# A change to a kernel

A Trainium2 kernel in raw Bass. Each change is traced through the code before it is run; then its result is given, and at the end why.

## The inputs

From the reference program:

~~~python
D_MODEL = 2048
BATCH = 1
SEQ = 512
DEPTH = 1
CHUNK = 64
Q_BLOCK = 128
N_MIXERS = 3
N_HEADS = 4
HEAD_DIM = 256
ATTN_WIDTH = N_HEADS * HEAD_DIM
DIFF_QK_DIM = HEAD_DIM // 2
D_FF = -(-8 * D_MODEL // (3 * 256)) * 256
RMS_EPS = 1e-6
DIFF_EPS = 1e-5
ALIBI_MAX_EXP = 8.0
HI = lax.Precision.HIGHEST
kernel_name = "chunk_causal_hybrid_fox_stickbreak_diffattn"
_drawn_inputs = setup_inputs
def setup_inputs(seed: int = 0) -> dict:
    key = jax.random.key(seed)
    keys = jax.random.split(key, 20)
    D, H, A = D_MODEL, N_HEADS, ATTN_WIDTH
    n_fox = len(range(0, DEPTH, N_MIXERS))
    n_sb = len(range(1, DEPTH, N_MIXERS))
    n_diff = len(range(2, DEPTH, N_MIXERS))
    def nrm(i, shape, scale):
        return jax.random.normal(keys[i], shape, jnp.float32) * scale
    return {
        "x": nrm(0, (BATCH, SEQ, D), 1.0),
        "norm_mix": 1.0 + nrm(1, (DEPTH, D), 0.02),
        "fox_w_in": nrm(2, (n_fox, D, 3 * A + H), D ** -0.5),
        "fox_b_f": 2.0 + nrm(3, (n_fox, H), 0.5),
        "fox_w_out": nrm(4, (n_fox, A, D), A ** -0.5),
        "sb_w_in": nrm(5, (n_sb, D, 3 * A), D ** -0.5),
        "sb_w_out": nrm(6, (n_sb, A, D), A ** -0.5),
        "diff_w_in": nrm(7, (n_diff, D, 3 * A), D ** -0.5),
        "diff_lambda_q1": nrm(8, (n_diff, DIFF_QK_DIM), 0.1),
        "diff_lambda_k1": nrm(9, (n_diff, DIFF_QK_DIM), 0.1),
        "diff_lambda_q2": nrm(10, (n_diff, DIFF_QK_DIM), 0.1),
        "diff_lambda_k2": nrm(11, (n_diff, DIFF_QK_DIM), 0.1),
        "diff_subln": 1.0 + nrm(12, (n_diff, HEAD_DIM), 0.02),
        "diff_w_out": nrm(13, (n_diff, A, D), A ** -0.5),
        "norm_ffn": 1.0 + nrm(14, (DEPTH, D), 0.02),
        "ffn_w_gate_up": nrm(15, (DEPTH, D, 2 * D_FF), D ** -0.5),
        "ffn_w_down": nrm(16, (DEPTH, D_FF, D), D_FF ** -0.5),
        "final_norm": 1.0 + nrm(17, (D,), 0.02),
    }
def setup_inputs(seed=0):
    import zlib
    import numpy as np
    out = dict(_drawn_inputs(seed))
    spreads = {}
    factors = {'norm_mix': 4.331, 'norm_ffn': 4.0, 'final_norm': 2.822}
    for name, (base, spread) in spreads.items():
        noise = np.random.default_rng([zlib.crc32(name.encode()), seed]).standard_normal(out[name].shape)
        drawn = base * np.exp(spread * noise) if base else spread * noise
        out[name] = __import__('jax').numpy.asarray(drawn.astype(out[name].dtype))
    for name, factor in factors.items():
        out[name] = (out[name] * factor).astype(out[name].dtype)
    return out
~~~

## The kernel

This version passes the check below. Parts that the changes do not touch are left out, as marked.

~~~python
from contextlib import ExitStack
import concourse.bass as bass
from concourse import mybir
F32 = mybir.dt.float32
F32R = mybir.dt.float32r
ALU = mybir.AluOpType
ACT = mybir.ActivationFunctionType
AX = mybir.AxisListType.X
P = 128
SLAB = 2048
RAW = 3
RING = 2
BANK = 512
RMS_EPS = 1e-6
FLT_MAX = 3.4028234e38
QK, VV = 4, 2
PER_HEAD = QK + VV
PASSES = ((0, 0), (0, 1), (1, 0))
class At:
    def __init__(self, off, per=0, i=0):
        assert per % (RAW * RING) == 0
        self.off, self.per, self.i = off, per, i
        self.raw, self.ring = off % RAW, off % RING
    def count(self, more=0):
        return self.per * self.i + (self.off + more)
    def landed(self):
        return (16 * (self.per // RAW)) * self.i + 16 * (self.off // RAW + 1)
    def plus(self, j):
        return At(self.off + j, self.per, self.i)
HALF = 256
QK8 = 8
PART = 1024
G0_PARTS, G_PARTS = 26, 36
G0_PRODUCTS, G_PRODUCTS = 22, 32
G0_HIGHS, G_HIGHS = 18, 28
def counted(first, per, r, more):
    return more if r is None else per * r + (first + more)
class Unit:
    def __init__(self, r, u):
        self.r, self.u = r, u
        self.nth = u - 2 if r is None else u
        self.first = 4 + 7 * self.nth if r is None else 7 * u
    def part(self, e):
        return counted(G0_PARTS, G_PARTS, self.r, self.first + e + 1)
# ... lines 45 to 51 stand in the diff
        return counted(4, 8, self.r, 2 * self.nth + j)
    def silu(self, j):
        return 2 + 2 * self.nth + j if self.r is None else 8 * self.r + (6 + 2 * self.nth + j)
    def act(self):
        return counted(4, 4, self.r, self.u + 1)
LOADS_0 = {("B11", 2): (0, 1), ("B12", 2): (1, 1), ("B22", 2): (4, 2), ("B21", 2): (5, 2),
           ("B11", 3): (2, 2), ("B12", 3): (3, 2), ("B22", 3): (4, 3), ("B21", 3): (5, 3),
           ("gate", 0): (2, 1), ("gate", 1): (3, 1), ("up", 0): (4, 1), ("up", 1): (5, 1),
           ("down", 0): (1, 2), ("down", 1): (0, 2), ("down", 2): (4, 4), ("down", 3): (3, 3),
           ("down", 4): (5, 4), ("down", 5): (2, 3), ("down", 6): (4, 5), ("down", 7): (3, 4)}
LOADS = {("B11", 0): (0, 1), ("B12", 0): (1, 1), ("B22", 0): (4, 1), ("B21", 0): (5, 1),
         ("B11", 1): (2, 1), ("B12", 1): (3, 1), ("B22", 1): (4, 2), ("B21", 1): (5, 2),
         ("B11", 2): (0, 2), ("B12", 2): (1, 2), ("B22", 2): (4, 3), ("B21", 2): (5, 3),
         ("B11", 3): (2, 2), ("B12", 3): (3, 2), ("B22", 3): (4, 4), ("B21", 3): (5, 4),
         ("down", 0): (1, 3), ("down", 1): (0, 3), ("down", 2): (4, 5), ("down", 3): (3, 3),
         ("down", 4): (5, 5), ("down", 5): (2, 3), ("down", 6): (4, 6), ("down", 7): (3, 4)}
SLOT_LOADS_0 = (2, 2, 3, 4, 5, 4)
SLOT_LOADS = (3, 3, 3, 4, 6, 5)
def fox_layer(nc, x, norm_mix, w_in, b_f, w_out, norm_ffn, w_gu, w_down, norm_out, out):
    _, S, D = x.shape
    H = b_f.shape[1]
    A = w_out.shape[1]
    HD = A // H
    F = w_down.shape[1]
    NT, ND = S // P, D // P
    NH = HD // P
    NK = A // P
    NC = D // BANK
    OWN = (3, 2)
    G = 4
    GROUPS = F // P // G
    FFN = 3 * G
    SCALE = HD ** -0.5
    FIRST_WO = PER_HEAD * H
    FIRST_FFN = FIRST_WO + 2 * NC
    SLABS = FIRST_FFN + FFN * GROUPS
    TRI = NT * (NT + 1) // 2 * P
    assert S == BANK and ND * P == SLAB and NC == NT == G == 4 and NH == 2 and GROUPS * G * P == F
# ... lines 90 to 100 left out
    with ExitStack() as ctx:
        def sb(name, shape, dt=F32):
            return ctx.enter_context(nc.sbuf_tensor(name, shape, dt))
        def sem(name):
            return ctx.enter_context(nc.semaphore(name))
# ... lines 106 to 109 left out
        hT = [sb(f"hT_{n}", [P, ND, S], F32R) for n in ("hi", "lo")]
        split = [sb(f"split_{n}", [P, RING, SLAB], F32R) for n in ("hi", "lo")]
        raw = sb("raw", [P, RAW, SLAB])
        oT = [sb(f"oT_{n}", [P, NK, S], F32R) for n in ("hi", "lo")]
        with ExitStack() as later:
            def over(name, cols, dt=F32):
                return later.enter_context(nc.sbuf_tensor(name, [P, cols], dt))
            xres_flat = over("xres", NT * D)
            s3 = [over(f"s3_{n}", 4 * S, F32R) for n in ("hi", "lo")]
            qq = over("qq", 2 * HALF)
            cc = over("cc", S)
            ga = over("ga", S)
        with ExitStack() as later:
            over("under_gain", NT * D)
            gain = over("gain", D)
        with ExitStack() as later:
            over("under_sy", NT * D + 3 * S)
            sy = over("sy", S)
            over("under_sz", 3 * S)
            sz = over("sz", S)
        xres = xres_flat[:].rearrange("p (t d) -> p t d", d=D)
        qk = [[sb(f"{w}T_{n}", [P, NH, S], F32R) for n in ("hi", "lo")] for w in "qk"]
        v = [sb(f"v_{n}", [P, NT, HD], F32R) for n in ("hi", "lo")]
        pT = [sb(f"pT_{n}", [P, TRI], F32R) for n in ("hi", "lo")]
        vT = sb("vT", [P, NH, S])
        decay_h = sb("decay_h", [P, S], F32R)
        tmp = sb("tmp", [P, 4, BANK])
        decay_t = sb("decay_t", [P, S], F32R)
        decay_s = sb("decay_s", [P, S], F32R)
        bound = sb("bound", [P, P])
        wf = sb("wf", [P, ND, H])
        rows = sb("rows", [P, H, 4])
        row_of = sb("row_of", [P, 8])
        head_of = sb("head_of", [P, H])
        bf_all = sb("bf_all", [P, H])
        bf = sb("bf", [P, 1])
        negmax = sb("negmax", [P, NT])
        rowsum = sb("rowsum", [P, NT])
        rinv = sb("rinv", [P, NT])
# ... lines 149 to 154 stand in the diff
        rstd = sb("rstd", [P, NT])
        warm = f32(decay_s[:])
        ps = ctx.enter_context(nc.psum_tensor("ps", [P, 8, BANK], F32))
        PROJ = (0, 1)
        PVB = (2, 3)
        GATE = PVB[0]
        SC = (4, 5, 6, 7)
        YB = ((0, 1, 7, 4), (2, 3, 5, 6))
        GU = ((2, 3), (0, 1))
        def flat(t):
            return t[:, :, :].rearrange("p a b -> p (a b)")
        h_ffn = [flat(t).rearrange("p (h k t) -> p h k t", k=ND, t=HALF) for t in hT]
        def quarter(part, h, second):
            return flat(hT[part])[:, (2 * h + second) * SLAB:(2 * h + second + 1) * SLAB]
        aT = [quarter(part, 1, 0).rearrange("p (f s) -> p f s", s=S) for part in range(2)]
        A11, A12, A22, S1, S2, S3, S4 = (
            [quarter(part, 0, 0) for part in range(2)], [quarter(part, 0, 1) for part in range(2)],
            [quarter(part, 1, 1) for part in range(2)],
            [flat(oT[part])[:, 0:SLAB] for part in range(2)], [flat(oT[part])[:, SLAB:2 * SLAB] for part in range(2)],
            [s3[part][:, :] for part in range(2)], [split[part][:, 1, :] for part in range(2)])
        A21 = [quarter(part, 1, 0) for part in range(2)]
        SEVEN = ((A11, 0), (S1, 1), (S2, 0), (S4, 2), (S3, 0), (A12, 3), (A22, 0))
        def bank_of(u, which):
            return (PROJ + PVB)[(u + which) % 4]
        def slot(n):
            return flat(raw)[:, n * PART:(n + 1) * PART]
        def ring(part, n):
            return split[part][:, 0, (n % 2) * PART:(n % 2 + 1) * PART]
        def parts(r, more):
            return counted(G0_PARTS, G_PARTS, r, more)
        def products_done(r, more):
            return counted(G0_PRODUCTS, G_PRODUCTS, r, more)
        def highs(r, more):
            return counted(G0_HIGHS, G_HIGHS, r, more)
        def y_before(r):
            return NT * NC if r is None else NT * NC * r + 2 * NT * NC
        def n_unit_parts(r):
            return G0_HIGHS if r is None else G_HIGHS
        def place(r, name, i):
            return (LOADS_0 if r is None else LOADS)[name, i]
        def wait_loaded(eng, r, name, i):
            n, nth_load = place(r, name, i)
            eng.wait_ge(part_in[n], 16 * nth_load if r is None else (16 * SLOT_LOADS[n]) * r
                        + 16 * (SLOT_LOADS_0[n] + nth_load))
        def units(r):
            return [Unit(r, u) for u in range(2 if r is None else 0, G)]
# ... lines 201 to 213 left out
        var_step = sem("var_step")
        rstd_ready = sem("rstd_ready")
        h_ready = sem("h_ready")
        scaled = sem("scaled")
        h_pool = sem("h_pool")
        weighted = sem("weighted")
        out_act = sem("out_act")
        out_dve = sem("out_dve")
        h_turned = sem("h_turned")
        hT_hi = sem("hT_hi")
        hT_done = sem("hT_done")
        pad_hi = sem("pad_hi")
        pad_lo = sem("pad_lo")
        warmed = sem("warmed")
        f_done = sem("f_done")
        gate_v = sem("gate_v")
        gate_s = sem("gate_s")
        qk_hi = sem("qk_hi")
        qk_done = sem("qk_done")
        v_taken = sem("v_taken")
        decay_ready = sem("decay_ready")
        s_done = sem("s_done")
        masked = sem("masked")
        max_ready = sem("max_ready")
        exp_done = sem("exp_done")
        inv_ready = sem("inv_ready")
        p_ready = sem("p_ready")
        vt_done = sem("vt_done")
        v_hi = sem("v_hi")
        v_ready = sem("v_ready")
        pt_done = sem("pt_done")
        pt_hi = sem("pt_hi")
        pt_ready = sem("pt_ready")
        pv_done = sem("pv_done")
# ... lines 248 to 253 stand in the diff
        product = sem("product")
        s_sum = sem("s_sum")
        s_hi = sem("s_hi")
        s_lo = sem("s_lo")
        q_copied = sem("q_copied")
        combined = sem("combined")
        y_done = sem("y_done")
        added = sem("added")
        silu_done = sem("silu_done")
        a_done = sem("a_done")
        a_hi = sem("a_hi")
        a_ready = sem("a_ready")
        block = ctx.enter_context(nc.Block())
        def tmp_row(tb):
            return tmp[:, :, :].rearrange("p a b -> p (a b)")[:, p_at[tb]:p_at[tb] + (tb + 1) * P]
        def pad(part):
            return oT[0][:, part * 4:(part + 1) * 4, :].rearrange("p a b -> p (a b)").rearrange(
                "p (k n) -> p k n", n=P)
        def own_chunks(norm, tb, q):
            return NT * sum(OWN[:norm]) + OWN[norm] * tb + q + 1
        def shared_chunks(norm, tb, q):
            return NT * (norm * NC - sum(OWN[:norm])) + (NC - OWN[norm]) * tb + q - OWN[norm] + 1
        def wait_normalised(eng, norm, tb, q):
            if q < OWN[norm]:
                eng.wait_ge(h_ready, own_chunks(norm, tb, q))
            else:
                eng.wait_ge(h_pool, shared_chunks(norm, tb, q))
        DOWN = [(cb, tb) for cb in range(NC) for tb in range(NT)]
        LAST_DOWN = DOWN[:NT * (NC - 2)] + [(2, 0), (2, 1), (3, 0), (3, 1), (2, 2), (3, 2), (2, 3), (3, 3)]
        def nth(cb, tb, last=True):
            return (LAST_DOWN if last else DOWN).index((cb, tb)) + 1
        def down_bank(cb, tb, last):
            return (PROJ + PVB)[tb] if last and cb == NC - 1 else SC[tb]
        def finish_before(cb, tb, finish):
# ... lines 288 to 292 left out
        def squared(cb, tb):
            return NT + NT * NC + nth(cb, tb)
# ... lines 295 to 325 left out
        def _(sp):
            def load(at, view, source, first=False):
                if not first:
                    sp.wait_ge(lo_ready, at.count(1 - RAW))
                sp.dma_start(view, source).then_inc(raw_in[at.raw], 16)
# ... lines 331 to 339 left out
            for tb in range(NT):
                sp.dma_start(xres[:, tb, :], x_v[:, tb, :]).then_inc(x_in[tb], 16)
                if tb == 0:
                    sp.dma_start(gain[:], norm_mix.rearrange("a d -> (a d)").partition_broadcast(P)
                                 ).then_inc(gain_in, 16)
                if tb == 1:
                    with nc.allow_non_contiguous_dma(reason="the gate's four columns"):
                        sp.dma_start(wf[:], w_in_v[:, :, 3 * A:3 * A + H]).then_inc(wf_in, 16)
            sp.dma_start(bf_all[:], b_f.rearrange("a h -> (a h)").partition_broadcast(P)).then_inc(bf_in, 16)
            load_head(0)
            with sp.Fori(1, H) as h:
# ... lines 351 to 357 left out
            def load_part(r, name, i):
                n, _ = place(r, name, i)
                if name == "down":
                    cb, second = divmod(i, 2)
                    k = 2 * second if r is None else G * r + (G + 2 * second)
                    source = w_down_v[:, bass.ds(k, 2), cb * BANK:(cb + 1) * BANK]
                    view = slot(n).rearrange("p (k n) -> p k n", n=BANK)
                else:
                    if r is None and name in ("gate", "up"):
                        up, second, u = name == "up", i, 1
                    else:
                        up, second, u = name in ("B12", "B22"), name in ("B21", "B22"), i
                    col = u * P + up * F if r is None else (G * P) * r + (G * P + u * P + up * F)
                    source = w_gu_v[:, QK8 * second:QK8 * second + QK8, bass.ds(col, P)]
                    view = slot(n).rearrange("p (k n) -> p k n", n=P)
                sp.dma_start(view, source).then_inc(part_in[n], 16)
            def load_units(r):
                every = units(r)
                if r is None:
                    sp.wait_ge(lo_ready, FIRST_FFN)
                    load_part(r, "gate", 0)
                    load_part(r, "gate", 1)
                    sp.wait_ge(lo_ready, FIRST_FFN + 1)
                    load_part(r, "up", 0)
                    load_part(r, "up", 1)
                    sp.wait_ge(lo_ready, FIRST_FFN + 2)
                    load_part(r, "B11", 2)
                    load_part(r, "B12", 2)
                    for n, (name, u) in enumerate((("B11", 3), ("B12", 3), ("B22", 2), ("B21", 2))):
                        sp.wait_ge(t_lo, n + 1)
                        load_part(r, name, u)
                else:
                    for n, name, u in ((1, "B12", 0), (2, "B11", 0), (5, "B21", 0), (6, "B11", 1), (7, "B22", 0),
                                       (8, "B12", 1)):
                        sp.wait_ge(t_lo, parts(r, n - 8))
# ... lines 393 to 404 stand in the diff
                        load_part(r, *(("down", 1) if end else ("B11", u + 2)))
            def is_last(r):
                return isinstance(r, int) and r == GROUPS - 2
# ... lines 408 to 418 stand in the diff
                for i in (6, 7):
                    sp.wait_ge(t_lo, parts(r, n_unit_parts(r) + i - 3))
                    load_part(r, "down", i)
            def load_last(cb):
                n = LAST_RAW[cb]
                sp.dma_start(raw[:, n, :].rearrange("p (k n) -> p k n", n=BANK),
                             w_down_v[:, (GROUPS - 1) * G:GROUPS * G, cb * BANK:(cb + 1) * BANK]
                             ).then_inc(raw_in[n], 16)
            load_group(None)
            with sp.Fori(0, GROUPS - 2) as r:
                load_group(r)
# ... lines 430 to 436 stand in the diff
            sp.wait_ge(lo_ready, LAST + 1)
            load_last(3)
            for tb in range(NT):
                for q, ready, count in ((1, out_act, 1), (3, out_dve, 1), (0, out_dve, 2), (2, out_act, 2)):
                    sp.wait_ge(ready, 2 * tb + count)
                    sp.dma_start(out_v[:, tb, q * BANK:(q + 1) * BANK], y(tb, q)).then_inc(out_done, 16)
            sp.wait_ge(out_done, 16 * NT * NC)
        @block.gpsimd
        def _(pool):
            nc.gpsimd.memset(warm, 0.0).then_inc(const_set, 1)
            nc.gpsimd.memset(half[:], -0.5).then_inc(const_set, 1)
            nc.gpsimd.memset(ident[:], 0.0).then_inc(const_set, 1)
            nc.gpsimd.memset(bound[:], FLT_MAX).then_inc(const_set, 1)
            nc.gpsimd.memset(rows[:], 0.0).then_inc(const_set, 1)
            pool.wait_ge(const_set, 5)
            nc.gpsimd.affine_select(out=ident[:], in_=ident[:], compare_op=ALU.not_equal, fill=1.0, base=0,
                                    pattern=[[-1, P]], channel_multiplier=1).then_inc(const_set, 1)
            for part in range(2):
                nc.gpsimd.memset(oT[0][:, part * 4:(part + 1) * 4, :].bitcast(F32), 0.0).then_inc(const_set, 1)
            nc.gpsimd.affine_select(out=bound[:], in_=bound[:], compare_op=ALU.is_ge, fill=-FLT_MAX, base=0,
                                    pattern=[[-1, P]], channel_multiplier=1).then_inc(const_set, 1)
            nc.gpsimd.affine_select(out=rows[:], in_=rows[:], compare_op=ALU.not_equal, fill=1.0, base=0,
                                    pattern=[[-32, H], [-1, 4]], channel_multiplier=1).then_inc(const_set, 1)
            steps = 0
            def step(ins):
                nonlocal steps
                steps += 1
                ins.then_inc(var_step, 1)
                pool.wait_ge(var_step, steps)
            for norm in range(2):
                for tb in range(NT):
                    v1 = var[:, tb:tb + 1]
                    if norm == 0:
                        pool.wait_ge(sq_done, tb + 1)
                        total = sumsq[:, tb, 0:1]
                    else:
                        pool.wait_ge(sq_done, NT + NT * NC * norm - NT + tb + 1)
                        step(nc.gpsimd.tensor_tensor(out=pairs[:], in0=sumsq[:, tb, 0:2], in1=sumsq[:, tb, 2:4],
                                                     op=ALU.add))
                        step(nc.gpsimd.tensor_tensor(out=v1, in0=pairs[:, 0:1], in1=pairs[:, 1:2], op=ALU.add))
                        total = v1
                    step(nc.gpsimd.tensor_scalar(v1, total, 1.0 / D, RMS_EPS, ALU.mult, ALU.add))
                    nc.gpsimd.tensor_tensor(out=rstd[:, tb:tb + 1], in0=v1, in1=half[:],
                                            op=ALU.pow).then_inc(rstd_ready, 1)
                    if tb == 0:
                        pool.wait_ge(gain_in, 16 * (norm + 1))
                    for q in range(OWN[norm], NC):
                        pool.wait_ge(scaled, shared_chunks(norm, tb, q))
# ... lines 485 to 490 stand in the diff
                pool.wait_ge(sq_done, squared(cb, tb))
                if cb < NC - 1:
                    nc.gpsimd.tensor_tensor(out=y(tb, cb), in0=y(tb, cb), in1=gain_out[:, cb * BANK:(cb + 1) * BANK],
                                            op=ALU.mult).then_inc(weighted, 1)
                if cb == NC - 2:
                    step(nc.gpsimd.tensor_tensor(out=v1, in0=sumsq[:, tb, 0:1], in1=sumsq[:, tb, 1:2], op=ALU.add))
                    step(nc.gpsimd.tensor_tensor(out=v1, in0=v1, in1=sumsq[:, tb, 2:3], op=ALU.add))
                    step(nc.gpsimd.tensor_scalar(v1, v1, 1.0 / D, RMS_EPS, ALU.mult, ALU.add))
                if cb == NC - 1:
                    step(nc.gpsimd.tensor_scalar(v1, sumsq[:, tb, 3:4], 1.0 / D, v1, ALU.mult, ALU.add))
                    nc.gpsimd.tensor_tensor(out=rstd[:, tb:tb + 1], in0=v1, in1=half[:],
                                            op=ALU.pow).then_inc(rstd_ready, 1)
        CONSTS = 10
        @block.scalar
        def _(act):
            def split_hi(at, first=False):
                act.wait_ge(raw_in[at.raw], at.landed())
                if not first:
                    wait_used(act, at.plus(-RING))
                nc.scalar.activation(split[0][:, at.ring, :], raw[:, at.raw, :], ACT.Copy).then_inc(hi_ready, 1)
            def take_hT(norm, tb, chunks=range(NC)):
                for q in chunks:
                    act.wait_ge(h_turned, 4 * NT * norm + 4 * tb + q + 1)
                    nc.scalar.activation(turned_to(0, norm, tb, q),
                                         ps[:, turned(norm, tb, q)[0], :].rearrange("p (c t) -> p c t", t=P),
                                         ACT.Copy).then_inc(hT_hi, 1)
            def scale(norm, tb):
                act.wait_ge(rstd_ready, NT * norm + tb + 1)
                for q in range(OWN[norm], NC):
                    if tb:
                        act.wait_ge(h_turned, 4 * NT * norm + 4 * tb + q - 3)
                    nc.scalar.activation(tmp[:, q, :], y(tb, q), ACT.Copy,
                                         scale=rstd[:, tb:tb + 1]).then_inc(scaled, 1)
            def softmax(h):
# ... lines 525 to 548 left out
            def head(at, h, before=None):
                fresh = before is None
# ... lines 551 to 605 left out
            with act.Fori(1, H) as h:
# ... lines 607 to 614 left out
            act.wait_ge(pt_ready, PT_BANKS * H)
            for cb in range(NC):
                act.dma_start(xres[:, :, cb * BANK:(cb + 1) * BANK],
                              x_v[:, :, cb * BANK:(cb + 1) * BANK]).then_inc(x_in[cb], 16)
            act.dma_start(gain[:], norm_ffn.rearrange("a d -> (a d)").partition_broadcast(P)).then_inc(gain_in, 16)
            def square(count, cb, tb, scratch):
                act.wait_ge(added, count)
                nc.scalar.activation(scratch, y(tb, cb),
                                     ACT.Square, accum_out=sumsq[:, tb, cb:cb + 1]).then_inc(sq_done, 1)
            split_hi(wo.plus(2))
            for cb in range(NC - 1):
                for tb in range(NT):
                    square(NT * cb + tb + 1, cb, tb, ps[:, YB[cb % 2][tb], :])
                split_hi(wo.plus(2 * cb + 3))
                if cb < NC - 2:
                    split_hi(wo.plus(2 * cb + 4))
            last = NC - 1
            for tb in range(NT):
                if tb == NT - 1:
                    split_hi(wo.plus(2 * NC))
                square(NT * last + tb + 1, last, tb, ps[:, YB[last % 2][tb], :])
                if tb == NT - 1:
                    split_hi(wo.plus(2 * NC + 1))
                    scale(1, tb)
                if tb:
                    take_hT(1, tb - 1)
                if tb < NT - 1:
                    scale(1, tb)
            take_hT(1, NT - 1)
            def finish(tb):
                act.wait_ge(rstd_ready, NT * 2 + tb + 1)
                for cb in (1, 2):
                    act.wait_ge(weighted, weighed(cb, tb))
                    nc.scalar.activation(y(tb, cb), y(tb, cb), ACT.Copy,
                                         scale=rstd[:, tb:tb + 1]).then_inc(out_act, 1)
            def part_hi(r, n, source):
                if n >= 2:
                    if n - 2 < n_unit_parts(r):
                        act.wait_ge(highs_read, highs(r, n - 1))
                    elif n % 2 == 0:
                        act.wait_ge(product, products_done(r, n_unit_parts(r) + (n - n_unit_parts(r)) // 2))
                    else:
                        act.wait_ge(y_done, y_before(r) + NT * ((n - n_unit_parts(r)) // 2))
                elif r is None:
                    wait_used(act, At(FIRST_FFN))
                elif n == 0:
                    act.wait_ge(product, products_done(r, 0))
                else:
                    act.wait_ge(y_done, y_before(r))
                nc.scalar.activation(ring(0, n), source, ACT.Copy).then_inc(t_hi, 1)
            def plain_hi(r, n, name, i):
# ... lines 666 to 672 stand in the diff
            def copy_q(at, j):
                act.wait_ge(product, at.product(j))
                act.wait_ge(combined, at.combined(0))
                nc.scalar.activation(qq[:, j * HALF:(j + 1) * HALF], ps[:, bank_of(at.u, j), 0:HALF],
                                     ACT.Copy).then_inc(q_copied, 1)
            def gate_one(at):
                act.wait_ge(combined, at.combined(4))
                nc.scalar.activation(ga[:, 0:HALF], ga[:, 0:HALF], ACT.Silu).then_inc(silu_done, 1)
            def gate_two(at):
                act.wait_ge(product, at.product(6))
                nc.scalar.activation(ga[:, HALF:S], ps[:, bank_of(at.u, 0), 0:HALF], ACT.Silu).then_inc(silu_done, 1)
            def act_hi(r, f, source):
                act.wait_ge(a_done, counted(4, 4, r, f + 1))
                nc.scalar.activation(aT[0][:, f, :], source, ACT.Copy).then_inc(a_hi, 1)
            def unit(at, before, then):
                if before:
                    gate_two(before)
                sum_hi(at, 2)
                copy_q(at, 0)
                if before:
                    act_hi(at.r, before.u, ga[:, :])
                plain_hi(at.r, at.first + 3, "B22", at.u)
                copy_q(at, 1)
                sum_hi(at, 4)
                plain_hi(at.r, at.first + 5, "B21", at.u)
                sum_hi(at, 6)
                if then:
                    plain_hi(at.r, then.first, "B11", then.u)
                elif is_last(at.r):
                    last_hi(0)
                else:
                    down_hi(at.r, 0)
                gate_one(at)
                if then:
# ... lines 707 to 709 left out
            def is_last(r):
                return isinstance(r, int) and r == GROUPS - 2
            def all_units(r):
                every = units(r)
                for at, before, then in zip(every, [None] + every[:-1], every[1:] + [None]):
                    unit(at, before, then)
            def group(r, following):
                all_units(r)
                at = units(r)[-1]
# ... lines 719 to 722 left out
                plain_hi(following, 0, "B11", 0)
                sum_hi(Unit(following, 0), 1)
            def last_hi(cb):
                act.wait_ge(raw_in[LAST_RAW[cb]], LAST_LANDED[cb])
                at = units(GROUPS - 2)[-1]
# ... lines 728 to 760 left out
            plain_hi(None, 4, "B11", 2)
# ... lines 762 to 769 left out
            with act.Fori(0, GROUPS - 2) as r:
                group(r, r + 1)
            all_units(GROUPS - 2)
            at = units(GROUPS - 2)[-1]
# ... lines 774 to 777 left out
            for cb, tb in LAST_DOWN:
# ... lines 779 to 782 left out
                square(NT * NC * GROUPS + nth(cb, tb), cb, tb, tmp[:, tb, :])
                finish_before(cb, tb, finish)
        @block.vector
        def _(dve):
# ... lines 787 to 844 left out
            def head(at, h, head_col, before=None):
                fresh = before is None
# ... lines 847 to 884 left out
            nc.vector.tensor_tensor(row_of[:, 4:5], row_of[:, 0:1], row_of[:, 1:2], ALU.add).then_inc(stat, 1)
            nc.vector.tensor_tensor(row_of[:, 5:6], row_of[:, 2:3], row_of[:, 3:4], ALU.add).then_inc(stat, 1)
# ... lines 887 to 893 left out
            nc.vector.tensor_scalar(z, ps[:, GATE, :], bf[:, 0:1], None, ALU.add).then_inc(gate_v, 1)
# ... lines 895 to 899 left out
            nc.vector.tensor_tensor_scan(cum, z, logs, 0.0, ALU.mult, ALU.add).then_inc(gate_v, 1)
# ... lines 901 to 905 left out
            nc.vector.tensor_scalar(mixed, f32(decay_h[:]), row_of[:, 0:1], row_of[:, 5:6], ALU.mult,
                                    ALU.add).then_inc(gate_v, 1)
            nc.vector.tensor_scalar(z, f32(decay_h[:]), row_of[:, 6:7], row_of[:, 4:5], ALU.mult,
                                    ALU.add).then_inc(gate_v, 1)
            dve.wait_ge(gate_v, 8)
            nc.vector.scalar_tensor_tensor(decay_t[:], logs, row_of[:, 1:2], mixed, ALU.mult,
                                           ALU.add).then_inc(gate_v, 1)
            nc.vector.scalar_tensor_tensor(decay_s[:], logs, row_of[:, 7:8], z, ALU.mult,
                                           ALU.add).then_inc(gate_v, 1)
            dve.wait_ge(gate_v, 10)
            head(At(0, PER_HEAD, 0), 0, head_of[:, 0:1])
            with dve.Fori(1, H) as h:
# ... lines 918 to 924 left out
            def add(count, cb, bank, tb):
                dve.wait_ge(y_done, count)
                part = y(tb, cb)
                nc.vector.tensor_tensor(part, ps[:, bank, :], part, ALU.add).then_inc(added, 1)
            split_lo(wo.plus(2))
            for cb in range(NC - 1):
                dve.wait_ge(x_in[cb], 32)
                for tb in range(NT):
                    add(NT * cb + tb + 1, cb, YB[cb % 2][tb], tb)
# ... lines 934 to 938 left out
            for tb in range(NT):
                if tb == NT - 1:
                    split_lo(wo.plus(2 * NC))
                add(NT * cb + tb + 1, cb, YB[cb % 2][tb], tb)
# ... lines 943 to 959 left out
            def part_lo(r, n, source):
                dve.wait_ge(t_hi, parts(r, n + 1))
# ... lines 962 to 968 left out
                elif r is None:
# ... lines 970 to 974 left out
                nc.vector.tensor_tensor(ring(1, n), source, f32(ring(0, n)), ALU.subtract).then_inc(t_lo, 1)
            def named_lo(r, n, name, i):
                part_lo(r, n, slot(place(r, name, i)[0]))
            def unit_lo(at, e):
                named_lo(at.r, at.first + e, ("B11", "B11", "B11", "B22", "B12", "B21", "B11")[e], at.u)
            def down_lo(r, i):
                named_lo(r, n_unit_parts(r) + i, "down", i)
            def sum_of(at, into, other):
                x1, x2 = (slot(place(at.r, name, at.u)[0]) for name in (into, other))
                nc.vector.tensor_tensor(x1, x1, x2, ALU.add).then_inc(t_sum, 1)
            def first_sum(at):
                dve.wait_ge(t_lo, at.part(0))
                wait_loaded(dve, at.r, "B12", at.u)
                sum_of(at, "B11", "B12")
            def second_sum(at):
                dve.wait_ge(t_lo, at.part(1))
                wait_loaded(dve, at.r, "B22", at.u)
                sum_of(at, "B11", "B22")
            def combine(at, out, j, in0, in1, op):
                nc.vector.tensor_tensor(out, in0, in1, op).then_inc(combined, 1)
            def bank(at, which):
                return ps[:, bank_of(at.u, which), 0:HALF]
            def act_out(r, f, count):
                dve.wait_ge(silu_done, count)
                nc.vector.tensor_tensor(ga[:], ga[:], cc[:], ALU.mult).then_inc(a_done, 1)
            def act_lo(r, f, source):
                dve.wait_ge(a_hi, counted(4, 4, r, f + 1))
                nc.vector.tensor_tensor(aT[1][:, f, :], source, f32(aT[0][:, f, :]),
                                        ALU.subtract).then_inc(a_ready, 1)
            def unit(at, before, then):
                unit_lo(at, 1)
                second_sum(at)
                if before:
                    act_out(at.r, before.u, before.silu(2))
                unit_lo(at, 2)
                if before:
                    act_lo(at.r, before.u, ga[:])
                elif at.r is None:
                    act_lo(None, 0, ga[:])
# ... lines 1014 to 1021 stand in the diff
                nc.vector.tensor_tensor(cc[:, 0:HALF], qq[:, HALF:2 * HALF], bank(at, 0),
                                        ALU.subtract).then_inc(combined, 1)
                unit_lo(at, 4)
                dve.wait_ge(product, at.product(3))
# ... lines 1026 to 1033 stand in the diff
                unit_lo(at, 6)
                dve.wait_ge(product, at.product(5))
                dve.wait_ge(a_ready, counted(4, 4, at.r, at.u))
                nc.vector.tensor_tensor(ga[:, 0:HALF], bank(at, 3), qq[:, 0:HALF], ALU.add).then_inc(combined, 1)
                if then:
                    unit_lo(then, 0)
                    first_sum(then)
                elif is_last(at.r):
                    last_lo(0)
                else:
                    down_lo(at.r, 0)
            def is_last(r):
                return isinstance(r, int) and r == GROUPS - 2
            def all_units(r):
                every = units(r)
                for at, before, then in zip(every, [None] + every[:-1], every[1:] + [None]):
                    unit(at, before, then)
            def group(r, following):
                all_units(r)
                at = units(r)[-1]
                down_lo(r, 1)
                act_out(r, at.u, at.silu(2))
                act_lo(r, at.u, ga[:])
                for cb in range(NC):
                    if cb < NC - 1:
                        down_lo(r, 2 * cb + 2)
                    else:
                        unit_lo(Unit(following, 0), 0)
                        first_sum(Unit(following, 0))
                    for tb in range(NT):
                        add(y_before(r) + nth(cb, tb, last=False), cb, SC[tb], tb)
                    if cb < NC - 1:
                        down_lo(r, 2 * cb + 3)
            def last_lo(cb):
                dve.wait_ge(hi_ready, LAST + cb + 1)
# ... lines 1069 to 1075 left out
            def sum_piece(i):
# ... lines 1077 to 1079 left out
                step(sy[:], f32(A22[0][:, c]), f32(A22[1][:, c]), ALU.add)
# ... lines 1081 to 1083 left out
                step(qq[:], f32(A21[0][:, c]), f32(A21[1][:, c]), ALU.add)
                dve.wait_ge(s_sum, 6 * i + 2)
                step(sy[:], qq[:], sy[:], ALU.subtract)
                step(sz[:], f32(A11[0][:, c]), f32(A11[1][:, c]), ALU.add)
# ... lines 1088 to 1096 left out
            def fourth_piece(i):
                c = slice(i * S, (i + 1) * S)
                dve.wait_ge(s_lo, 12 + i)
                step(qq[:], f32(A12[0][:, c]), f32(A12[1][:, c]), ALU.add)
                dve.wait_ge(s_sum, 24 + 3 * i + 1)
                step(qq[:], qq[:], f32(S2[0][:, c]), ALU.add)
                dve.wait_ge(s_sum, 24 + 3 * i + 2)
                step(qq[:], qq[:], f32(S2[1][:, c]), ALU.add)
# ... lines 1105 to 1127 left out
            with dve.Fori(0, GROUPS - 2) as r:
                group(r, r + 1)
            all_units(GROUPS - 2)
            at = units(GROUPS - 2)[-1]
# ... lines 1132 to 1134 left out
            for cb, tb in LAST_DOWN:
                add(y_before(at.r) + nth(cb, tb), cb, down_bank(cb, tb, True), tb)
# ... lines 1137 to 1140 left out
        def _(pe):
            def products(bank, stationary, moving, tiles, first=True, last=True):
                for t in tiles:
                    for sp, mp in PASSES:
                        ins = nc.tensor.matmul(bank, stationary(sp, t), moving(mp, t),
                                               start=first and t == tiles[0] and (sp, mp) == PASSES[0],
                                               stop=last and t == tiles[-1] and (sp, mp) == PASSES[-1])
# ... lines 1148 to 1204 left out
            def head(at, h, before=None):
                fresh = before is None
# ... lines 1207 to 1250 left out
            with pe.Fori(1, H) as h:
# ... lines 1252 to 1276 left out
            def half(cb, part, tb):
# ... lines 1278 to 1285 left out
            for cb in range(1, NC - 1):
                for part in range(2):
                    for tb in range(NT):
                        half(cb, part, tb)
            for tb, part in ((0, 0), (1, 0), (0, 1), (1, 1), (2, 0), (2, 1), (3, 0), (3, 1)):
                if part == 1 and tb == 2:
                    turn(1, 0)
                half(NC - 1, part, tb)
# ... lines 1294 to 1301 left out
            def plain_part(n, bank, second):
# ... lines 1303 to 1309 left out
                pe.wait_ge(t_lo, n + 1)
# ... lines 1311 to 1314 left out
            def half_product(at, e):
# ... lines 1316 to 1327 left out
                pe.wait_ge(t_lo, at.part(e))
# ... lines 1329 to 1333 left out
            def unit(at):
                first = at.r is None and at.nth == 0
# ... lines 1336 to 1363 left out
            def bank_free(r, cb, tb, last=False):
                before = nth(cb - 1, tb, last) if cb else nth(NC - 1, tb, last=False) - NT * NC
# ... lines 1366 to 1371 left out
            def group(r):
                for at in units(r):
                    unit(at)
                for cb in range(NC):
                    for second in range(2):
                        pe.wait_ge(t_lo, parts(r, n_unit_parts(r) + 2 * cb + second + 1))
                        if cb == 0:
                            pe.wait_ge(a_ready, counted(4, 4, r, 2 * second + 2))
# ... lines 1380 to 1399 left out
            with pe.Fori(0, GROUPS - 2) as r:
                group(r)
            r = GROUPS - 2
            for at in units(r):
# ... lines 1404 to 1409 left out
            pe.wait_ge(a_ready, counted(4, 4, r, G - 1))
# ... lines 1411 to 1414 left out
            pe.wait_ge(a_ready, counted(4, 4, r, G))
# ... lines 1416 to 1439 left out
~~~

## The check

Each version is built for the chip and then run in the instruction-level simulator with its race detector on. The run must end, and the outputs must be finite and agree with the reference within bounds. A version can fail by a data race, a semaphore race, a deadlock, NaN or inf, wrong values, a read of memory that it has not written, or a refusal by the build. The simulator fills memory that was never written with NaN and refuses most reads of bytes that still belong to an earlier tile. The race detector takes semaphore waits and drains, with what follows from them, as order. Queue order serves between TensorE's matmuls and transposes, except in the row-tile case below; on another engine it does not order a compute instruction's write after an earlier compute instruction's read, whatever the distance. It also counts as data races, when nothing orders them, two engines on one PSUM bank and 32-partition quadrant, reads included; two matmuls from different row tiles of one tiling mode into one bank and quadrant; and two Pool instructions in which different Q7 cores both read or both write the same 16 partitions, the cores being counted from each operand's start partition. A wait on an engine's compute instruction covers its earlier compute instructions. Most reads of SBUF or PSUM bytes last written under another tensor's name are refused, padding included.

## Change 1, to the kernel above

~~~diff
--- before.py
+++ after.py
@@ -45,7 +45,9 @@
     def product(self, e):
         return counted(G0_PRODUCTS, G_PRODUCTS, self.r, self.first + e + 1)
     def sums(self, j):
-        return counted(8, 16, self.r, 4 * self.nth + j)
+        return counted(4, 8, self.r, 2 * self.nth + j)
+    def summed(self):
+        return 16 * (self.nth + 1) if self.r is None else 64 * self.r + 16 * (2 + self.nth + 1)
     def combined(self, j):
         return counted(8, 16, self.r, 4 * self.nth + j)
     def copied(self, j):
@@ -149,6 +151,7 @@
         sb("mixer_rest", [P, 248])
         ident = sb("ident", [P, P])
         half = sb("half", [P, 1])
+        turn_of = sb("turn_of", [P, 1])
         sumsq = sb("sumsq", [P, NT, NC])
         pairs = sb("pairs", [P, 2])
         var = sb("var", [P, NT])
@@ -248,6 +251,8 @@
         o_hi = sem("o_hi")
         o_ready = sem("o_ready")
         t_sum = sem("t_sum")
+        sum_in = [sem(f"sum{j}_in") for j in (3, 4)]
+        turns = sem("turns")
         t_hi = sem("t_hi")
         t_lo = sem("t_lo")
         highs_read = sem("highs_read")
@@ -393,12 +398,12 @@
                         load_part(r, name, u)
                 for at in every[:-1]:
                     u, end = at.u, at.u == G - 2
-                    sp.wait_ge(t_sum, at.sums(3))
+                    sp.wait_ge(t_lo, at.part(4))
                     load_part(r, "B22", u + 1)
                     if not (end and is_last(r)):
                         sp.wait_ge(t_lo, at.part(4))
                         load_part(r, *(("down", 0) if end else ("B12", u + 2)))
-                    sp.wait_ge(t_sum, at.sums(4))
+                    sp.wait_ge(t_lo, at.part(6))
                     load_part(r, "B21", u + 1)
                     sp.wait_ge(t_lo, at.part(6))
                     if not (end and is_last(r)):
@@ -408,11 +413,11 @@
             def load_group(r):
                 load_units(r)
                 at = units(r)[-1]
-                sp.wait_ge(t_sum, at.sums(3))
+                sp.wait_ge(t_lo, at.part(4))
                 load_part(r, "down", 2)
                 sp.wait_ge(t_lo, at.part(4))
                 load_part(r, "down", 3)
-                sp.wait_ge(t_sum, at.sums(4))
+                sp.wait_ge(t_lo, at.part(6))
                 load_part(r, "down", 4)
                 sp.wait_ge(t_lo, at.part(6))
                 load_part(r, "down", 5)
@@ -430,7 +435,7 @@
             load_units(GROUPS - 2)
             load_last(0)
             at = units(GROUPS - 2)[-1]
-            sp.wait_ge(t_sum, at.sums(4))
+            sp.wait_ge(t_lo, at.part(6))
             load_last(1)
             sp.wait_ge(t_lo, at.part(6))
             load_last(2)
@@ -485,6 +490,25 @@
                         nc.gpsimd.tensor_tensor(out=tmp[:, q, :], in0=tmp[:, q, :],
                                                 in1=gain[:, q * BANK:(q + 1) * BANK],
                                                 op=ALU.mult).then_inc(h_pool, 1)
+            def add_part(at, j, into, other):
+                x1, x2 = (slot(place(at.r, name, at.u)[0]) for name in (into, other))
+                if at.r is not None or at.nth or j:
+                    pool.wait_ge(turns, counted(4, 8, at.r, 2 * at.nth + j))
+                nc.gpsimd.tensor_tensor(out=turn_of[:], in0=half[:], in1=half[:], op=ALU.add).then_inc(turns, 1)
+                pool.dma_start(x1, x2, accum_op=ALU.add).then_inc(sum_in[j], 16)
+            def unit_sums(at):
+                pool.wait_ge(t_sum, at.sums(2))
+                add_part(at, 0, "B12", "B22")
+                pool.wait_ge(t_lo, at.part(2))
+                wait_loaded(pool, at.r, "B21", at.u)
+                add_part(at, 1, "B11", "B21")
+            for at in units(None):
+                unit_sums(at)
+            with pool.Fori(0, GROUPS - 2) as r:
+                for at in units(r):
+                    unit_sums(at)
+            for at in units(GROUPS - 2):
+                unit_sums(at)
             pool.wait_ge(gain_in, 16 * 3)
             for cb, tb in LAST_DOWN:
                 v1 = var[:, tb:tb + 1]
@@ -666,7 +690,10 @@
                 wait_loaded(act, r, name, i)
                 part_hi(r, n, slot(place(r, name, i)[0]))
             def sum_hi(at, e):
-                act.wait_ge(t_sum, at.sums((0, 1, 2, 0, 3, 0, 4)[e]))
+                if e < 4:
+                    act.wait_ge(t_sum, at.sums(e))
+                else:
+                    act.wait_ge(sum_in[e // 2 - 2], at.summed())
                 part_hi(at.r, at.first + e, slot(place(at.r, "B12" if e == 4 else "B11", at.u)[0]))
             def down_hi(r, i):
                 plain_hi(r, n_unit_parts(r) + i, "down", i)
@@ -1014,8 +1041,6 @@
                     act_lo(None, 1, cc[:])
                     dve.wait_ge(a_ready, 2)
                 unit_lo(at, 3)
-                dve.wait_ge(t_sum, at.sums(2))
-                sum_of(at, "B12", "B22")
                 dve.wait_ge(q_copied, at.copied(2))
                 dve.wait_ge(product, at.product(2))
                 dve.wait_ge(a_done, counted(4, 4, at.r, at.u))
@@ -1026,8 +1051,6 @@
                 dve.wait_ge(combined, at.combined(1))
                 nc.vector.tensor_tensor(cc[:, 0:HALF], bank(at, 2), cc[:, 0:HALF], ALU.add).then_inc(combined, 1)
                 unit_lo(at, 5)
-                dve.wait_ge(t_lo, at.part(2))
-                sum_of(at, "B11", "B21")
                 dve.wait_ge(product, at.product(4))
                 nc.vector.tensor_tensor(cc[:, HALF:S], qq[:, HALF:2 * HALF], bank(at, 0),
                                         ALU.subtract).then_inc(combined, 1)
~~~

### Trace

1. The hunks.
- `Unit.sums`: two `t_sum` counts per unit instead of four; new `summed()`.
- New SBUF tensor `turn_of` [P,1]; new semaphores `sum_in[0..1]`, `turns`.
- SP `load_units`, `load_group`, tail: waits on `sums(3)`, `sums(4)` become `t_lo` waits at `part(4)`, `part(6)`.
- Pool: `add_part`, `unit_sums`; B12+=B22 and B11+=B21 become accumulating DMAs between `raw` slots, each behind a dummy `tensor_tensor` into `turn_of`; a Pool `Fori`.
- ACT `sum_hi`: e=4, 6 wait on `sum_in`.
- DVE `unit`: two `sum_of` calls go, with their waits `t_sum >= sums(2)` and `t_lo >= part(2)`.

2. `t_sum` counts. DVE now increments only in `first_sum` and `second_sum`. Group None has units u=2,3 (nth 0,1): counts 1..4, `sums(j)=2*nth+j`. Group r: `8r+4+2*nth+j`; r=0,u=0 gives 5,6; u=3 gives 11,12; r=1 starts at 13. GROUPS = 5632/128/4 = 11, the last r is 9. ACT's `Unit(following,0)` with `following=r+1` evaluates the same form. `sum_hi(1)` waits `sums(1)` and `sum_hi(2)` waits `sums(2)`, as the old table gave. The counts agree.

3. `sum_in` counts. Each unit adds 16 to each semaphore. `summed()`: None gives 16, 32; r=0 gives 48..96; r=1 starts at 64+48=112; r=9,u=3 gives 576+96=672 = 42 units × 16. Index `e//2-2` is 0 for e=4 (B12) and 1 for e=6 (B11), matching `add_part` j.

4. Can two DMAs be in flight on one `sum_in`, so that a wait is met by mixed increments? The Trainium skill, "DMA: Bandwidth & Descriptors", warns of exactly this. The next unit's j=0 DMA waits `t_sum >= sums(2)` of that unit. DVE issues that `second_sum` after `unit_lo(at,4)` and `unit_lo(at,6)` of the unit before, whose `part_lo` opens with `dve.wait_ge(t_hi, parts(r, n + 1))`. That high part was made after ACT's `sum_in[0]` and `sum_in[1]` waits. Both earlier DMAs have therefore fully landed and been waited for before the next unit's DMAs are issued. One DMA per semaphore is in flight at a time.

5. DMA j=0, B12+=B22 (r≥0, u=0: slot 1 += slot 4). Earlier reader of B12: `first_sum`, whose increment `sums(1)` precedes `sums(2)` on DVE, and a wait covers earlier instructions. Landing: DVE waited `wait_loaded` for B12 and B22 before those sums, so `pool.wait_ge(t_sum, at.sums(2))` carries both loads. Concurrent accesses to B22: ACT `plain_hi(first+3)` and DVE `unit_lo(at,3)`, both reads. B12 is next read at e=4: ACT behind `sum_in[0]`, DVE behind `t_hi`. The bytes are `raw` under its own name, written by SP loads. No unordered write remains here.

6. DMA j=1, B11+=B21 (slot 0 += slot 5). B11 was last written by `second_sum` (covered by Pool's earlier `t_sum` wait) and last read by ACT `sum_hi(2)` and DVE `unit_lo(at,2)`; `pool.wait_ge(t_lo, at.part(2))` covers DVE, and ACT through `t_hi`. `wait_loaded(pool, ..., "B21")`: r=0,u=0 waits `part_in[5] >= 0 + 16*(4+1) = 80`, the fifth load of slot 5. Could SP push that semaphore further before Pool has waited? The next load into slot 5 waits `t_lo >= part(6)`, which follows `sum_in[1]`, which follows Pool's wait. The two DMAs of a unit touch slots {1,4} and {0,5}, or {3,4} and {2,5}: disjoint. The values match the old order: B12+B22, and B11+B12+B22+B21.

7. Reloads by SP. Slot 4 (B22 u+1, `down 2`) after `part(4)`: that implies DVE `unit_lo(3)`, ACT's read at e=3, and `sum_in[0]` through `sum_hi(4)`, so the DMA's source read is complete. Slot 5 after `part(6)` likewise through `sum_hi(6)`. B12's and B11's slots keep their old waits, which now include the DMAs' writes by the same chain. In the tail, `load_last(0)` is issued after the waits for u=2 of r=9: u=3 uses slots 2,3,4,5, so only `raw[:,0]` (slots 0,1) is free, released by `part(4)` and `part(6)` of u=2, both waited. `LAST_RAW` is left out. `load_last(1)` and `(2)` follow `part(6)` of u=3, when slots 2 to 5 are released.

8. Do the later SP waits close a cycle? B22(u+1) needs `t_lo part(4)` of u; DVE needs it at `second_sum` of u+1, after `unit_lo(at,6)`. ACT's path in `unit`: `sum_hi(4)` needs the Pool DMA, which needs `second_sum(at)`, early in DVE's unit. `sum_hi(6)` needs `part(2)` and B21(u), loaded after `part(6)` of u-1, or for u=0 at `parts(r, 5-8)`. B21 of group None u=2 loads at `t_lo >= 4`, below `part(2) = 7`. `down 2` and `down 4` are consumed after the last unit. Pool reaches the new code after `h_pool` of norm 1, which needs nothing from the FFN's units. No cycle appears.

9. `turns` and `turn_of`. First call (None, nth 0, j 0): no wait, count 1. Then waits 1, 2, 3; r=0: `4+2*nth+j` = 4..11; r=1 from 12; r=9 last waits 72+4+7=83, count 84. Each dummy waits for all dummies before it, so the writes to `turn_of` and the reads of `half` among them are ordered. `half` was memset and waited at `const_set >= 5`. `turn_of` is never read. Operands are SBUF fp32, legal on Pool.

10. Neighbours of the first dummy. It reads `half`, last read by the `pow` for norm 1, tb 3: two Pool reads with no direct wait. Both operands start at partition 0, so the same core reads the same 16 partitions. Besides, `pool.wait_ge(scaled, ...)` follows ACT's wait on `rstd_ready`, which orders that `pow`. The last dummy against the final `pow`: same partitions and cores, reads only; and `step` waits on Pool instructions in between cover it. Its neighbour on `tmp` shares no bytes.

11. Removed DVE waits. `t_sum >= sums(2)` guarded only the removed sum; `unit_lo(at,2)` is ordered through `t_hi`. `t_lo >= part(2)` guarded the removed write. The `cc` and `qq` lines keep their printed waits on `q_copied`, `product`, `a_done`, `combined`; DVE-side ordering to later `cc` writes came from those, since both removed waits pointed at instructions on slots and ring only, though they also covered `act_out` (issued before `unit_lo(2)`), which `a_done` covers separately.

12. Legality. The same skill page states that accumulate during DMA belongs to GpSimd, which issues it here; dtypes are equal, so no cast; [128,1024] fp32 rows are contiguous. It warns that an accumulate must stand apart from other accesses of its destination, which steps 5 and 6 show. Its 2048-element limit on the compute unit is above 1024 per row. Three more semaphores: the printed list is under the 256 on the core, of which some are reserved. `turn_of` holds 4 bytes a partition, but `mixer_rest` hints at a tight layout and the total cannot be formed, since lines 106 to 109 are left out. Pool semaphore expressions in `Fori` have the form used on other engines.

13. Forecast. No race, count mismatch or cycle follows from the printed lines. The riskiest access is the accumulate into B11, closed by `pool.wait_ge(t_lo, at.part(2))` before it and `act.wait_ge(sum_in[e // 2 - 2], at.summed())` after it. Residual risk lies in the build (space, accumulating DMA within a Pool loop) and in lines left out. A pass is expected.

Verdict before the run: it passes the check (chance of passing: 69 in 100).

### Result

The version failed with a data race.

~~~text
RaceCondition: Single-core race (core 0)
WRITE(split_hi) without proper synchronization with prior op READ(split_hi) which is DVE instruction #298, but this WRITE is only synchronized with DVE instructions through #297.
Prior Instruction I-2361 : DVE TensorTensor wait:S[product]>=5 out=[dt.float32r@split_lo_set:[[4096, 128], [1, 1024]]] in=[dt.float32@raw_set:[[6144, 128], [1, 1024]], dt.float32@split_hi_set:[[4096, 128], [1, 1024]]] op=AluOpType.subtract  update:S[t_lo]++1
Current Instruction I-1174 : ACT Activation wait:S[highs_read]>=7 out=[dt.float32r@split_hi_set:[[4096, 128], [1, 1024]]] in=[dt.float32@raw_set+1024:[[6144, 128], [1, 1024]], 0, 1, 0] func=ActivationFunctionType.Copy  update:S[t_hi]++1
~~~

## Trying a fix

The current ACT write waits `highs_read>=7`, which is `highs(None, n - 1)` with n=8: `sum_hi(4)` of unit 2, reading B12 in slot 1. The prior DVE read (`product>=5`) takes slot 0 and the same half of `split_hi`: n=6, `unit_lo(at, 2)`. ACT's order reaches only #297, likely `second_sum`, just before it. The old `sums(3)` came from a DVE sum issued after `unit_lo(at, 3)`; `sum_in[0]` carries only `sums(2)`, so the changed `sum_hi` wait lost that order. `highs_read` covers PE's reading alone. Parts 5, 6 and the following part lose DVE's readings of 3, 4 and 5 likewise. ACT needs `t_lo` at `part(3)` before part 4 and `part(5)` before part 6; waiting in `sum_hi` serves all four.

~~~diff
--- before.py
+++ after.py
@@ -695,4 +695,5 @@
                 else:
                     act.wait_ge(sum_in[e // 2 - 2], at.summed())
+                    act.wait_ge(t_lo, at.part(e - 1))
                 part_hi(at.r, at.first + e, slot(place(at.r, "B12" if e == 4 else "B11", at.u)[0]))
             def down_hi(r, i):
~~~

`part(e - 1)` restores exactly the DVE progress that the old sums implied: through `unit_lo(at, 3)` at e=4 and `unit_lo(at, 5)` at e=6. Both lows need only highs that ACT issued earlier, so no cycle arises, and `t_lo` rises only on DVE in order. No space or count changes. What remains is a second fault behind this early stop, in the accumulating DMAs, the Pool loop or left-out lines. Chance of passing: 80 in 100.

The patched version passed the check.

The run confirms that the added `t_lo` wait cures the fault; the patched version was not run on a chip. `part(3)` asks one part more than the reported write needs, but also covers e=5; `part(5)` likewise asks one more than part 6 needs and covers the following part, so the try's "ACT needs" is too strong. The slot and half in the message fit n=4 as well, and the `product` wait in `part_lo` is left out; the printed order in `unit`, `second_sum` and then `unit_lo(at, 2)`, is what fixes n=6 and makes #297 `second_sum`. That the later three parts were exposed too was not reported by a run, and rests in part on TensorE lines that are left out. The forecast's "need only highs that ACT issued earlier" is false: `unit_lo(at, 5)` also follows `dve.wait_ge(product, at.product(3))`. As before the change, high part 4 starts only after low part 3, and high part 6 only after low part 5. Pool's waits before each DMA could instead carry this order, but that was not run.

## Why change 1 failed

By the check's rule, a write on another engine needs a semaphore chain from every earlier reader of its bytes; a wait on a compute instruction covers it and its engine's earlier compute instructions, not those after. Before the change, the position of DVE's third and fourth sums supplied that chain. A chip is exposed too: the Trainium skill, "Trainium Architecture — The Big Picture", states that engines synchronize only through semaphores. A late DVE would subtract a later part's high values.

The trace in hindsight. No step traced the destination of `part_hi`, the two-slot `ring(0, n)` in `split_hi`. Steps 5 to 7 followed `raw` slots. Step 11, "Removed DVE waits", listed the waits that went but not the two `t_sum` increments that went with `sum_of`, nor what ACT's waits on them covered. Step 3 checked the new `sum_in` wait for its counts alone.

The printed code showed the gap: `part_hi` has no `t_lo` wait, and `part_lo` reads `f32(ring(0, n))`. Step 13's "No race, count mismatch or cycle follows from the printed lines" is therefore false as to the race.

Step 11 also says that both removed waits covered `act_out`. Only `t_lo >= part(2)` did, since `second_sum` precedes `act_out`. The counts in steps 2, 3 and 9 recount correctly.

To carry over. When an operation moves off an engine and a consumer's wait moves to a new semaphore, list everything that the old wait also covered: the earlier instructions of the old engine and what that engine had itself waited for. Check the buffers that the consumer, and whatever waits on it, then reads or writes, ring slots included, against the earlier conflicting accesses that no other wait still orders.
